# A change to a kernel

A Trainium2 kernel in Tile. Each change is traced through the code before it is run; then its result is given, and at the end why.

## The inputs

From the reference program:

~~~python
D_MODEL = 1024
BATCH = 1
SEQ = 512
DEPTH = 1
GRID_W = 64
CTX_LEN = 256
EPS = 1e-6
N_MOD = 6
SGU_WIDTH = 1024
SGU_CHUNK = 128
SGU_GROUPS = 8
SGU_GROUP_DIM = SGU_WIDTH // SGU_GROUPS
GLA_HEADS = 4
GLA_KEY_DIM = D_MODEL // 2
GLA_VAL_DIM = D_MODEL
GLA_HEAD_K = GLA_KEY_DIM // GLA_HEADS
GLA_HEAD_V = GLA_VAL_DIM // GLA_HEADS
GLA_RANK = 16
GLA_GATE_NORMALIZER = 16.0
GLA_CHUNK = 64
D_FF = 2816
CONV_K = 3
IN_SPLITS = (SGU_WIDTH, SGU_WIDTH, GLA_KEY_DIM, GLA_VAL_DIM, D_MODEL, D_MODEL, GLA_KEY_DIM, GLA_VAL_DIM, 2 * GLA_RANK)
D_IN = sum(IN_SPLITS)
OFF_KVG = sum(IN_SPLITS[:6])
kernel_name = "hybrid_sgu_gla_convglu_prefix_dit"
_drawn_inputs = setup_inputs
def setup_inputs(seed: int = 0) -> dict:
    key = jax.random.key(seed)
    ks = jax.random.split(key, 32)
    def nrm(k, shape, scale):
        return jax.random.normal(k, shape, jnp.float32) * scale
    def gain(k, shape):
        return 1.0 + nrm(k, shape, 0.1)
    D = D_MODEL
    return {
        "x": nrm(ks[0], (BATCH, SEQ, D), 1.0),
        "c": nrm(ks[1], (BATCH, D), 1.0),
        "ctx": nrm(ks[2], (BATCH, CTX_LEN, D), 1.0),
        "c_ctx": nrm(ks[3], (D,), 1.0),
        "w_ada": nrm(ks[4], (DEPTH, D, N_MOD * D), 0.5 * D ** -0.5),
        "b_ada": nrm(ks[5], (DEPTH, N_MOD * D), 0.01),
        "norm1_g": gain(ks[6], (DEPTH, D)),
        "norm2_g": gain(ks[7], (DEPTH, D)),
        "w_in": nrm(ks[8], (DEPTH, D, D_IN), D ** -0.5),
        "sgu_ln_g": gain(ks[9], (DEPTH, SGU_WIDTH)),
        "sgu_ln_b": nrm(ks[10], (DEPTH, SGU_WIDTH), 0.01),
        "sgu_w": nrm(ks[11], (DEPTH, SGU_GROUPS, SGU_CHUNK, SGU_CHUNK), 0.5 * SGU_CHUNK ** -0.5),
        "sgu_b": gain(ks[12], (DEPTH, SGU_GROUPS, SGU_CHUNK)),
        "gla_w2": nrm(ks[13], (DEPTH, 2, GLA_RANK, GLA_KEY_DIM), GLA_RANK ** -0.5),
        "gla_b2": nrm(ks[14], (DEPTH, 2, GLA_KEY_DIM), 0.1),
        "gla_norm_g": gain(ks[15], (DEPTH, GLA_VAL_DIM)),
        "w_br_a": nrm(ks[16], (DEPTH, SGU_WIDTH, D), SGU_WIDTH ** -0.5),
        "w_br_b": nrm(ks[17], (DEPTH, GLA_VAL_DIM, D), GLA_VAL_DIM ** -0.5),
        "w_o": nrm(ks[18], (DEPTH, D, D), D ** -0.5),
        "ffn_w_up": nrm(ks[19], (DEPTH, D, 2 * D_FF), D ** -0.5),
        "ffn_conv_w": nrm(ks[20], (DEPTH, CONV_K, CONV_K, D_FF), 1.0 / CONV_K),
        "ffn_conv_b": nrm(ks[21], (DEPTH, D_FF), 0.01),
        "ffn_w_down": nrm(ks[22], (DEPTH, D_FF, D), D_FF ** -0.5),
        "final_norm_g": gain(ks[23], (D,)),
    }
def setup_inputs(seed=0):
    import zlib
    import numpy as np
    out = dict(_drawn_inputs(seed))
    spreads = {}
    factors = {'ctx': 4.032,
     'c_ctx': 6.136,
     'b_ada': 5.034,
     'sgu_ln_g': 8.0,
     'sgu_ln_b': 64.0,
     'sgu_b': 4.652,
     'gla_w2': 2.708,
     'gla_b2': 8.0,
     'gla_norm_g': 5.028,
     'ffn_conv_b': 31.983}
    for name, (base, spread) in spreads.items():
        noise = np.random.default_rng([zlib.crc32(name.encode()), seed]).standard_normal(out[name].shape)
        drawn = base * np.exp(spread * noise) if base else spread * noise
        out[name] = __import__('jax').numpy.asarray(drawn.astype(out[name].dtype))
    for name, factor in factors.items():
        out[name] = (out[name] * factor).astype(out[name].dtype)
    return out
~~~

## The kernel

This version passes the check below.

~~~python
from contextlib import ExitStack
import concourse.bass as bass
import concourse.tile as tile
from concourse import mybir
from concourse.masks import make_identity
from concourse._compat import with_exitstack
F32 = mybir.dt.float32
F32R = mybir.dt.float32r
BF16 = mybir.dt.bfloat16
U32 = mybir.dt.uint32
AF = mybir.ActivationFunctionType
ALU = mybir.AluOpType
AX = mybir.AxisListType
P = 128
D = 1024
S = 512
LC = 256
KT = 8
NH = 4
FF = 2816
FT = 22
GW = 64
EPS = 1e-6
O_U, O_VS, O_Q, O_R, O_GA, O_GB, O_K, O_V, O_LR = 0, 1024, 2048, 2560, 3584, 4608, 5632, 6144, 7168
HEAP = 44
LATE = 27
AHEAD = 3
@with_exitstack
def backbone_kernel(
    stack: ExitStack,
    tc: tile.TileContext,
    x, c, ctx, c_ctx, w_ada, b_ada, norm1_g, norm2_g, w_in, sgu_ln_g, sgu_ln_b, sgu_w, sgu_b,
    gla_w2, gla_b2, gla_norm_g, w_br_a, w_br_b, w_o, ffn_w_up, ffn_conv_w, ffn_conv_b,
    ffn_w_down, final_norm_g, out,
):
    nc = tc.nc
    V, A, G, T = nc.vector, nc.scalar, nc.gpsimd, nc.tensor
    cp = stack.enter_context(tc.tile_pool(name="cp", bufs=1))
    wp = stack.enter_context(tc.tile_pool(name="wp", bufs=5))
    hp = stack.enter_context(tc.tile_pool(name="hp", bufs=HEAP))
    lp = stack.enter_context(tc.tile_pool(name="lp", bufs=LATE))
    sp = stack.enter_context(tc.tile_pool(name="sp", bufs=8))
    pm = stack.enter_context(tc.tile_pool(name="pm", bufs=4, space=bass.MemoryType.PSUM))
    pg = stack.enter_context(tc.tile_pool(name="pg", bufs=4, space=bass.MemoryType.PSUM))
    cnt = [0]
    def nm(s):
        cnt[0] += 1
        return f"{s}_{cnt[0]}"
    def heap(shape, dt=F32, s="h"):
        return hp.tile(shape, dt, tag="h", name=nm(s))
    def late(shape, dt=F32, s="l"):
        return lp.tile(shape, dt, tag="l", name=nm(s))
    def small(n, s="s"):
        return sp.tile([P, n], F32, tag=f"sm{n}", name=nm(s))
    def mm():
        return pm.tile([P, 512], F32, tag="mm", name=nm("mm"))
    def gl():
        return pg.tile([P, 512], F32, tag="gl", name=nm("gl"))
    def const(shape, s, dt=F32):
        return cp.tile(shape, dt, tag=s, name=s)
    dma = nc.sync.dma_start
    ident = const([P, P], "ident")
    make_identity(nc, ident)
    ones = const([P, P], "ones")
    G.memset(ones, 1.0)
    maskf = const([P, P], "maskf")
    G.affine_select(out=maskf, in_=ones, pattern=[[1, P]], base=0, channel_multiplier=-1,
                    compare_op=ALU.is_ge, fill=0.0)
    maskb = const([P, P], "maskb")
    G.affine_select(out=maskb, in_=ones, pattern=[[-1, P]], base=0, channel_multiplier=1,
                    compare_op=ALU.is_ge, fill=0.0)
    eps_t = const([P, 1], "eps_t")
    G.memset(eps_t, EPS)
    one_t = const([P, 1], "one_t")
    G.memset(one_t, 1.0)
    masks = (maskf.bitcast(U32), maskb.bitcast(U32))
    r8 = lambda ap: ap.rearrange("(a p) -> a p", p=P)
    adma = nc.scalar.dma_start
    A.preload_act_table_set("natural_log_exp_and_others")
    rows_a = late([72, P], s="rows")
    for o, ap in ((0, c[0]), (8, c_ctx), (16, norm1_g[0]), (24, b_ada[0])):
        adma(rows_a[o:o + ap.shape[0] // P, :], r8(ap))
    def tok_load(ap, n, pool):
        tiles = []
        for t in range(n):
            pair = [pool([P, 512], s="xin") for _ in range(2)]
            for hf in range(2):
                dma(pair[hf], ap[t * P:(t + 1) * P, hf * 512:(hf + 1) * 512])
            tiles.append(pair)
        return tiles
    xin = tok_load(x[0], 4, heap)
    specs = []
    def w_cols(w, c0, n=P, k0=0, kn=KT):
        specs.append((w[k0 * P:(k0 + kn) * P, c0:c0 + n].rearrange("(k p) c -> p k c", p=P), kn, n))
    wi = w_in[0]
    FIRST = [(O_LR, 32), (O_Q, P), (O_K, P), (O_K + P, P)]
    for h in range(NH):
        if h >= 2:
            w_cols(wi, O_K + h * P)
        if h >= 1:
            w_cols(wi, O_Q + h * P)
        w_cols(wi, O_V + h * 256, 256, 0, 4)
        w_cols(wi, O_V + h * 256, 256, 4, 4)
    for q in range(4):
        w_cols(wi, O_VS + q * 256, 256, 0, 4)
        w_cols(wi, O_VS + q * 256, 256, 4, 4)
    for j in range(KT):
        w_cols(wi, O_U + j * P)
    for j in range(KT):
        w_cols(wi, O_GA + j * P)
        w_cols(w_br_a[0], j * P)
    for j in range(KT):
        w_cols(wi, O_R + j * P)
    for j in range(KT):
        w_cols(wi, O_GB + j * P)
        w_cols(w_br_b[0], j * P)
    for q in range(4):
        w_cols(w_o[0], q * 256, 256, 0, 4)
        w_cols(w_o[0], q * 256, 256, 4, 4)
    for f in range(FT):
        w_cols(ffn_w_up[0], f * P)
        w_cols(ffn_w_up[0], FF + f * P)
    for half in range(2):
        for k in range(FT // 2):
            w_cols(ffn_w_down[0], half * 512, 512, 2 * k, 2)
    raws, splits = {}, {}
    pos = [0, 0, 0]
    def stream_load(upto):
        while pos[0] < min(upto, len(specs)):
            i = pos[0]
            ap, kn, n = specs[i]
            raw = wp.tile([P, kn, n], F32, tag="raw", name=nm("raw"), bufs=4)
            dma(raw, ap)
            raws[i] = raw
            pos[0] += 1
    def stream_split(upto):
        while pos[1] < min(upto, len(specs)):
            i = pos[1]
            stream_load(i + 1)
            _, kn, n = specs[i]
            raw = raws.pop(i)
            wh = wp.tile([P, kn, n], F32R, tag="wh", name=nm("wh"))
            wl = wp.tile([P, kn, n], F32R, tag="wl", name=nm("wl"))
            A.copy(wh, raw)
            V.tensor_tensor(wl, raw, wh.bitcast(F32), op=ALU.subtract)
            splits[i] = (wh, wl)
            pos[1] += 1
    def weights():
        i = pos[2]
        pos[2] += 1
        stream_split(i + 2)
        stream_load(i + 1 + AHEAD)
        return splits.pop(i)
    GROUPS = (1, 1, 2, 2, 1, 1)
    NG = len(GROUPS)
    G0 = [sum(GROUPS[:i]) for i in range(NG)]
    fw = []
    for i, (c0, n) in enumerate(FIRST):
        wn = 96 if n == 32 else n
        raw = const([P, KT, n], "raw0") if i == 0 else wp.tile([P, KT, n], F32, tag="raw", name=nm("raw"), bufs=4)
        fw.append((raw, wp.tile([P, KT, wn], F32R, tag="wh", name=nm("wh")),
                   wp.tile([P, KT, wn], F32R, tag="wl", name=nm("wl"))))
    def ada_load(g):
        wa = []
        cg = GROUPS[g] * P
        nk = 512 // cg
        for kp in range(KT // nk):
            for kind in range(2):
                t_ = late([P, nk, cg], s="wa")
                c0 = kind * D + G0[g] * P
                dma(t_, w_ada[0, kp * nk * P:(kp + 1) * nk * P, c0:c0 + cg].rearrange("(k p) c -> p k c", p=P))
                wa.append(t_)
        return wa
    def first_load(g):
        for (raw, _, _), (c0, n) in zip(fw, FIRST):
            dma(raw[:, 2 * g:2 * g + 2, :],
                wi[2 * g * P:(2 * g + 2) * P, c0:c0 + n].rearrange("(k p) c -> p k c", p=P))
    was = {0: ada_load(0)}
    first_load(0)
    was[1] = ada_load(1)
    was[2] = ada_load(2)
    first_load(1)
    rows_b = late([40, P], s="rows")
    for o, ap in ((0, norm2_g[0]), (8, sgu_ln_g[0]), (16, sgu_ln_b[0]), (24, gla_norm_g[0])):
        G.dma_start(rows_b[o:o + 8, :], r8(ap))
    G.dma_start(rows_b[32:40, :], gla_b2[0].rearrange("d (h p) -> (d h) p", p=P))
    w2r = []
    for d in range(2):
        raw = late([96, 512], s="w2r")
        G.memset(raw, 0.0)
        for m in range(3):
            G.dma_start(raw[32 * m + 16 * d:32 * m + 16 * d + 16, :], gla_w2[0, d])
        w2r.append(raw)
    bg = []
    def tick(n=1):
        for _ in range(n):
            while bg:
                try:
                    next(bg[0])
                    break
                except StopIteration:
                    bg.pop(0)
    def drain():
        while bg:
            tick()
    def split_act(src, n=512, s="a", lo_pool=heap):
        hi = heap([P, n], F32R, s=s + "h")
        lo = lo_pool([P, n], F32R, s=s + "l")
        V.tensor_copy(hi, src)
        V.tensor_tensor(lo, src, hi.bitcast(F32), op=ALU.subtract)
        return hi, lo
    def prod_cm(ps, w, acts, c0=0, n=512):
        wh, wl = w
        for k in range(KT):
            ah, al = acts[k]
            for i, (a, b) in enumerate(((wh, ah), (wh, al), (wl, ah))):
                T.matmul(ps, a[:, k, :], b[:, c0:c0 + n], start=(k == 0 and i == 0),
                         stop=(k == KT - 1 and i == 2))
    def prod_tm(ps, w2, acts, t):
        for k in range(KT):
            wh, wl = w2[k // 4]
            ah, al = acts[k]
            for i, (a, b) in enumerate(((ah, wh), (ah, wl), (al, wh))):
                T.matmul(ps, a[:, t * P:(t + 1) * P], b[:, k % 4, :], start=(k == 0 and i == 0),
                         stop=(k == KT - 1 and i == 2))
    def rstd_of(ss, n, dim):
        r = small(n, "rstd")
        A.activation(r, ss, AF.Sqrt, bias=eps_t, scale=1.0 / dim)
        V.reciprocal(r, r)
        return r
    def columns(rows, n, name, bank=mm):
        ps = bank()
        T.transpose(ps[:, :n], rows, ident[:n, :n])
        cols_ = const([P, n], name)
        V.tensor_copy(cols_, ps[:, :n])
        return cols_
    vec_a = columns(rows_a, 72, "vec_a")
    cT, n1g, bada = vec_a[:, 0:16], vec_a[:, 16:24], vec_a[:, 24:72]
    warm = mm()
    for i in range(10):
        T.matmul(warm[:, :256], ones, ident.unsqueeze(1).to_broadcast([P, 2, P]), start=True, stop=True)
    wsb = small(1, "warm")
    V.tensor_copy(wsb, warm[:, 0:1])
    sg = small(16, "sg")
    A.activation(sg, cT, AF.Exp, scale=-1.0)
    V.tensor_scalar(sg, sg, 1.0, None, op0=ALU.add)
    V.reciprocal(sg, sg)
    cs = const([P, KT, 32], "cs")
    V.memset(cs, 0.0)
    V.tensor_tensor(cs[:, :, 0], cT[:, 0:8], sg[:, 0:8], op=ALU.mult)
    V.tensor_tensor(cs[:, :, 1], cT[:, 8:16], sg[:, 8:16], op=ALU.mult)
    def rstd_ln(ss, n, dim):
        v, r, t_ = small(n, "v"), small(n, "r"), small(n, "t")
        V.tensor_scalar(v, ss, 1.0 / dim, EPS, op0=ALU.mult, op1=ALU.add)
        A.activation(r, v, AF.Ln)
        A.activation(r, r, AF.Exp, scale=-0.5)
        V.tensor_tensor(t_, r, r, op=ALU.mult)
        V.scalar_tensor_tensor(t_, t_, -0.5, v, op0=ALU.mult, op1=ALU.mult)
        V.scalar_tensor_tensor(r, t_, 1.5, r, op0=ALU.add, op1=ALU.mult)
        return r
    def norm_in(tiles, n):
        ss = small(2 * n, "ss")
        for t in range(n):
            for hf in range(2):
                junk = heap([P, 512], BF16, s="junk")
                ia = A.activation(junk, tiles[t][hf], AF.Square, accum_out=ss[:, hf * n + t:hf * n + t + 1])
        V.tensor_tensor(ss[:, 0:n], ss[:, 0:n], ss[:, n:2 * n], op=ALU.add)
        rs = rstd_ln(ss[:, 0:n], n, D)
        for hf in range(2):
            for t in range(n):
                if t % 3 == 2:
                    A.mul(tiles[t][hf], tiles[t][hf], rs[:, t:t + 1])
                else:
                    iv = V.tensor_scalar(tiles[t][hf], tiles[t][hf], rs[:, t:t + 1], None, op0=ALU.mult)
        return ia, iv
    ia, iv = norm_in(xin, 4)
    selm = const([P, 4], "selm")
    for i in range(4):
        V.tensor_tensor(selm[:, i:i + 1], ident[:, 32 * (i // 2) + i % 2:32 * (i // 2) + i % 2 + 1],
                        ident[:, 64 + 32 * (i // 2) + i % 2:64 + 32 * (i // 2) + i % 2 + 1], op=ALU.add)
    bsc1 = const([P, 8], "bsc1")
    V.tensor_scalar(bsc1, bada[:, 8:16], 1.0, None, op0=ALU.add)
    am, bm_ = const([P, KT, 2], "am"), const([P, KT, 2], "bm")
    def first_split(g):
        ks = slice(2 * g, 2 * g + 2)
        for raw, wh, wl in fw:
            if raw.shape[2] == 32:
                for m in range(3):
                    cm = slice(32 * m, 32 * m + 32)
                    A.copy(wh[:, ks, cm], raw[:, ks, :])
                    V.tensor_tensor(wl[:, ks, cm], raw[:, ks, :], wh[:, ks, cm].bitcast(F32), op=ALU.subtract)
            else:
                A.copy(wh[:, ks, :], raw[:, ks, :])
                V.tensor_tensor(wl[:, ks, :], raw[:, ks, :], wh[:, ks, :].bitcast(F32), op=ALU.subtract)
    hx, hc = [], []
    def ada_group(g, wa):
        ng = GROUPS[g]
        k0, cg = G0[g], ng * P
        nk = 512 // cg
        aps = gl()
        for k in range(KT):
            for kind in range(2):
                j = kind + 2 * (k % 2)
                T.matmul(aps[32 * j:32 * j + 32, :cg], cs[:, k, :], wa[2 * (k // nk) + kind][:, k % nk, :],
                         start=(k < 2), stop=(k >= KT - 2), tile_position=(0, 32 * j))
        xps = []
        for k in range(k0, k0 + ng):
            ps = (mm, gl)[g > 0]()
            for t in range(4):
                T.transpose(ps[:, t * P:(t + 1) * P], xin[t][k // 4][:, (k % 4) * P:(k % 4 + 1) * P], ident)
            xps.append(ps)
        asb = heap([P, cg], s="asb")
        V.tensor_copy(asb, aps[:, :cg])
        sel = gl()
        for b in range(ng):
            T.matmul(sel[:, b * 4:b * 4 + 4], asb[:, b * P:(b + 1) * P], selm, start=True, stop=True)
        sv = sel[:, :4 * ng].rearrange("p (b k r) -> p b k r", b=ng, k=2)
        ks = slice(k0, k0 + ng)
        V.tensor_tensor(am[:, ks, :], sv[:, :, 1, :], bsc1[:, ks].unsqueeze(2).to_broadcast([P, ng, 2]), op=ALU.add)
        V.tensor_tensor(am[:, ks, :], am[:, ks, :], n1g[:, ks].unsqueeze(2).to_broadcast([P, ng, 2]), op=ALU.mult)
        ia = V.tensor_tensor(bm_[:, ks, :], sv[:, :, 0, :], bada[:, ks].unsqueeze(2).to_broadcast([P, ng, 2]), op=ALU.add)
        for k in range(k0, k0 + ng):
            if g == 0:
                with tc.issue_after(ia.ins):
                    first_split(0)
            f = heap([P, S], s="hf")
            A.activation(f, xps[k - k0], AF.Identity, bias=bm_[:, k, 0:1], scale=am[:, k, 0:1])
            hx.append(split_act(f, S, "hx"))
    def ctx_turn(k2):
        ps = gl()
        for kk in range(2):
            k = 2 * k2 + kk
            for t in range(2):
                o = kk * 256 + t * P
                T.transpose(ps[:, o:o + P], cin[t][k // 4][:, (k % 4) * P:(k % 4 + 1) * P], ident)
        return ps
    def ctx_mod(k2, ps):
        f = heap([P, 2, LC], s="hcf")
        hi = heap([P, 2, LC], F32R, s="hch")
        lo = heap([P, 2, LC], F32R, s="hcl")
        for kk in range(2):
            k = 2 * k2 + kk
            A.activation(f[:, kk, :], ps[:, kk * 256:(kk + 1) * 256], AF.Identity, bias=bm_[:, k, 1:2],
                         scale=am[:, k, 1:2])
            hc.append((hi[:, kk, :], lo[:, kk, :]))
        V.tensor_copy(hi, f)
        V.tensor_tensor(lo, f, hi.bitcast(F32), op=ALU.subtract)
    def lr_stack(dst, ps):
        V.tensor_copy(dst, ps)
        V.tensor_tensor(dst[64:96, :], ps[64:96, :], dst[64:96, :].bitcast(F32), op=ALU.subtract)
    QS = float(P) ** -0.5
    kxs, qxs = {}, {}
    def first_out(i):
        if i == 0:
            lr_stack(lrx, fps[0][:96, :])
            return
        store, h = ((qxs, 0), (kxs, 0), (kxs, 1))[i - 1]
        t_ = heap([P, S], s="kq")
        if store is qxs:
            A.mul(t_, fps[i], QS)
        else:
            V.tensor_copy(t_, fps[i])
        store[h] = t_
    ada_group(0, was.pop(0))
    lrx = heap([96, S], F32R, s="lrx")
    fps = [mm() for _ in range(4)]
    for g in range(NG):
        k0, ng = G0[g], GROUPS[g]
        if g + 3 < NG:
            was[g + 3] = ada_load(g + 3)
            if g < 2:
                first_load(g + 2)
        if g == 2:
            cin = tok_load(ctx[0], 2, late)
        if g == 3:
            norm_in(cin, 2)
        if g in (1, 2, 3):
            first_split(g)
        for z_, i in enumerate((0, 1, 2, 3) if g + 1 < NG else (1, 0, 2, 3)):
            raw, wh, wl = fw[i]
            if i == (1 if ng == 1 else 2) and g + 1 < NG:
                ada_group(g + 1, was.pop(g + 1))
            if g == NG - 1:
                cps = ctx_turn(z_)
            n = wh.shape[2]
            for k in range(k0, k0 + ng):
                ah, al = hx[k]
                for z, (a, b) in enumerate(((wh, ah), (wh, al), (wl, ah))):
                    T.matmul(fps[i][:n, :], a[:, k, :], b, start=(k == 0 and z == 0), stop=(k == KT - 1 and z == 2))
            if g == NG - 1:
                first_out(i)
                ctx_mod(z_, cps)
        if g == 3:
            vec_b = columns(rows_b, 40, "vec_b", gl)
    n2g, lng, lnb, gng, b2 = (vec_b[:, 8 * i:8 * i + 8] for i in range(5))
    w2s = []
    for d in range(2):
        raw = w2r[d]
        st = late([96, 512], F32R, s="w2s")
        V.tensor_copy(st, raw)
        V.tensor_tensor(st[32:64, :], raw[32:64, :], st[32:64, :].bitcast(F32), op=ALU.subtract)
        w2s.append(st)
    pmask = []
    for d in range(2):
        t_ = late([P, 4, P], s="pmask")
        G.memset(t_, 0.0)
        pmask.append(t_)
    lrc = heap([96, LC], F32R, s="lrc")
    o_tok = []
    oss = const([P, NH, 4], "oss")
    heads = [dict() for _ in range(NH)]
    def gate_col(h):
        return ([b2[:, d * 4 + h:d * 4 + h + 1] for d in range(2)],
                [w2s[d][:, h * P:(h + 1) * P] for d in range(2)])
    def step_zc(h):
        S_ = heads[h]
        bcol, wz = gate_col(h)
        zc = gl()
        for d in range(2):
            T.matmul(zc[:, d * LC:(d + 1) * LC], wz[d], lrc, start=True, stop=True)
        l = heap([P, 2, LC], s="lc")
        m = heap([P, 2, LC], s="mc")
        for d in range(2):
            zd = zc[:, d * LC:(d + 1) * LC]
            A.activation(l[:, d, :], zd, AF.Abs, bias=bcol[d])
            V.tensor_scalar(m[:, d, :], zd, bcol[d], 0.0, op0=ALU.add, op1=ALU.min)
        A.activation(l, l, AF.Exp, scale=-1.0)
        A.activation(l, l, AF.Ln, bias=one_t)
        for d in range(2):
            suf = heap([P, LC + 1], s="suf")
            if d == 0:
                V.memset(suf[:, LC:LC + 1], 0.0)
                V.tensor_tensor_scan(suf[:, LC - 1::-1], m[:, 0, ::-1], l[:, 0, ::-1], 0.0, op0=ALU.add,
                                     op1=ALU.subtract)
                e_in = suf[:, 1:LC + 1]
            else:
                V.memset(suf[:, 0:1], 0.0)
                V.tensor_tensor_scan(suf[:, 1:LC + 1], m[:, 1, :], l[:, 1, :], 0.0, op0=ALU.add, op1=ALU.subtract)
                e_in = suf[:, 0:LC]
            A.activation(l[:, d, :], e_in, AF.Exp, scale=1.0 / 16)
        S_["ec"] = l
    def step_zx(h):
        S_ = heads[h]
        bcol, wz = gate_col(h)
        zx = []
        for d in range(2):
            z = gl()
            T.matmul(z, wz[d], lrx, start=True, stop=True)
            zx.append(z)
        lx, mx = [], []
        for d in range(2):
            l_ = heap([P, 4, P], s="lx")
            A.activation(l_, zx[d], AF.Abs, bias=bcol[d])
            m_ = heap([P, 4, P], s="mx")
            V.tensor_scalar(m_, zx[d], bcol[d], 0.0, op0=ALU.add, op1=ALU.min)
            lx.append(l_)
            mx.append(m_)
        for t_ in lx:
            A.activation(t_, t_, AF.Exp, scale=-1.0)
        for t_ in lx:
            A.activation(t_, t_, AF.Ln, bias=one_t)
        S_["dec"], S_["eq"], S_["ek"] = [], [], []
        for d in range(2):
            bc = heap([P, 4, P], s="bc")
            for i in range(4):
                r = slice(None, None, 1 if d == 0 else -1)
                V.tensor_tensor_scan(bc[:, i, r], mx[d][:, i, r], lx[d][:, i, r], 0.0, op0=ALU.add, op1=ALU.subtract)
            mid, last = (63, 127) if d == 0 else (64, 0)
            bmid, blast = bc[:, :, mid], bc[:, :, last]
            dec = small(4, "dec")
            V.tensor_tensor(dec, blast, bmid, op=ALU.subtract)
            if d == 0:
                V.tensor_tensor(dec[:, 0:3], dec[:, 0:3], bc[:, 1:4, mid], op=ALU.add)
                V.tensor_copy(dec[:, 3:4], bc[:, 0, mid:mid + 1])
            else:
                V.tensor_tensor(dec[:, 1:4], dec[:, 1:4], bc[:, 0:3, mid], op=ALU.add)
                V.tensor_copy(dec[:, 0:1], bc[:, 3, mid:mid + 1])
            V.tensor_tensor(mx[d], bc, bmid.unsqueeze(2).to_broadcast([P, 4, P]), op=ALU.subtract)
            A.activation(dec, dec, AF.Exp, scale=1.0 / 16)
            A.activation(lx[d], mx[d], AF.Exp, scale=1.0 / 16)
            A.activation(bc, mx[d], AF.Exp, scale=-1.0 / 16)
            S_["dec"].append(dec)
            S_["eq"].append(lx[d])
            S_["ek"].append(bc)
    def step_decay(h, kx, qx, kc):
        S_ = heads[h]
        v4 = lambda ap: ap.rearrange("p (i t) -> p i t", i=4)
        S_["q"], S_["k"] = [], []
        for d in range(2):
            V.tensor_tensor(S_["ek"][d], v4(kx), S_["ek"][d], op=ALU.mult)
            V.tensor_tensor(S_["eq"][d], v4(qx), S_["eq"][d], op=ALU.mult)
            S_["k"].append(S_["ek"][d])
            S_["q"].append(S_["eq"][d])
        V.tensor_tensor(S_["ec"], S_["ec"], kc.unsqueeze(1).to_broadcast([P, 2, LC]), op=ALU.mult)
    def mm3(ps, a, b, start, stop):
        for z, (p_, q_) in enumerate(((a[0], b[0]), (a[0], b[1]), (a[1], b[0]))):
            T.matmul(ps, p_, q_, start=(start and z == 0), stop=(stop and z == 2))
    def split_ps(hi, lo, ps):
        A.copy(hi, ps)
        V.tensor_tensor(lo, ps, hi.bitcast(F32), op=ALU.subtract)
    def step_transpose(h):
        S_ = heads[h]
        tp = gl()
        for d in range(2):
            for t in range(2):
                T.transpose(tp[:, (2 * d + t) * P:(2 * d + t + 1) * P], S_["ec"][:, d, t * P:(t + 1) * P], ident)
        S_["kcT"] = [heap([P, 4, P], F32R, s="kcT") for _ in range(2)]
        split_ps(*S_["kcT"], tp)
        S_["kT"] = []
        for d in range(2):
            lo_ = d
            tp = gl()
            for i in range(lo_, lo_ + 3):
                T.transpose(tp[:, i * P:(i + 1) * P], S_["k"][d][:, i, :], ident)
            kT = [heap([P, 4, P], F32R, s="kT") for _ in range(2)]
            split_ps(*(z[:, lo_:lo_ + 3, :] for z in kT),
                     tp[:, lo_ * P:(lo_ + 3) * P].rearrange("p (i t) -> p i t", t=P))
            S_["kT"].append(kT)
    def step_scores(h):
        S_ = heads[h]
        for d in range(2):
            sc = gl()
            for i in range(4):
                T.matmul(sc[:, i * P:(i + 1) * P], S_["k"][d][:, i, :], S_["q"][d][:, i, :], start=True, stop=True)
            V.copy_predicated(pmask[d], masks[d].unsqueeze(1).to_broadcast([P, 4, P]),
                              sc.rearrange("p (i t) -> p i t", i=4))
        pt = heap([P, 512], s="pt")
        V.tensor_tensor(pt.rearrange("p (i t) -> p i t", i=4), pmask[0], pmask[1], op=ALU.add)
        S_["pt"] = split_act(pt, s="pt")
    def step_s0(h):
        S_ = heads[h]
        S_["st"] = []
        for d in range(2):
            s0 = gl()
            for t in range(2):
                mm3(s0[:, :256], [z[:, 2 * d + t, :] for z in S_["kcT"]], [z[:, t, :] for z in S_["vc"]],
                    t == 0, t == 1)
            st = [heap([P, 2, 256], s="st"), heap([P, 2, 256], s="st")]
            S_["st"].append([st[i // 2][:, i % 2, :] for i in range(4)])
            f = 3 if d == 0 else 0
            A.activation(S_["st"][d][0 if d == 0 else 3], s0[:, :256], AF.Copy, scale=S_["dec"][d][:, f:f + 1])
    def step_u(h):
        S_ = heads[h]
        for n in range(3):
            for d in range(2):
                i, j = (n, n + 1) if d == 0 else (3 - n, 2 - n)
                u = gl()
                mm3(u[:, :256], [z[:, i, :] for z in S_["kT"][d]], [z[:, i % 2, :] for z in S_["vx"][i // 2]],
                    True, True)
                tmp = heap([P, 256], s="stt")
                V.tensor_tensor(tmp, u[:, :256], S_["st"][d][i], op=ALU.add)
                V.tensor_scalar(S_["st"][d][j], tmp, S_["dec"][d][:, i:i + 1], None, op0=ALU.mult)
    def step_o(h, part):
        S_ = heads[h]
        if part == 0:
            S_["o"] = [late([P, 2, 256], s="o"), late([P, 2, 256], s="o")]
            o_tok.append(S_["o"])
        for i in ((1, 2), (0, 3))[part]:
            po = gl()
            oc = po[:, :256]
            for d in range(2):
                T.matmul(oc, S_["q"][d][:, i, :], S_["st"][d][i], start=(d == 0), stop=False)
            mm3(oc, [z[:, i * P:(i + 1) * P] for z in S_["pt"]], [z[:, i % 2, :] for z in S_["vx"][i // 2]],
                False, True)
            V.tensor_copy(S_["o"][i // 2][:, i % 2, :], oc)
            junk = heap([P, 256], BF16, s="junk")
            A.activation(junk, oc, AF.Square, accum_out=oss[:, h, i:i + 1])
        if part == 1:
            S_.clear()
    hooks = []
    def hook():
        if hooks:
            f = hooks.pop(0)
            f[0](*f[1:])
    kcs = {}
    def ctx_k(h, w):
        ps = mm()
        prod_cm(ps[:, :LC], w, hc, 0, LC)
        kcs[h] = heap([P, LC], s="kc")
        A.copy(kcs[h], ps[:, :LC])
    def v_start(h):
        heads[h]["vx"] = [[late([P, 2, 256], F32R, s="vx") for _ in range(2)] for _ in range(2)]
        heads[h]["vc"] = [late([P, 2, 256], F32R, s="vc") for _ in range(2)]
        return weights(), weights()
    def v_unit(h, w2, t):
        ps = mm()
        prod_tm(ps[:, :256], w2, hx if t < 4 else hc, t % 4)
        dst = heads[h]["vx"][t // 2] if t < 4 else heads[h]["vc"]
        split_ps(*(z[:, t % 2, :] for z in dst), ps[:, :256])
    def after(h):
        f = [(step_s0, h), (step_u, h)] + ([(step_zx, h + 2), (step_zc, h + 2)] if h + 2 < NH else [])
        return f + [(step_o, h, 0), (step_o, h, 1)]
    step_zx(0)
    w2 = v_start(0)
    for t in range(4):
        v_unit(0, w2, t)
    ps = mm()
    prod_cm(ps[:96, :LC], fw[0][1:], hc, 0, LC)
    lr_stack(lrc, ps[:96, :LC])
    for h in range(2):
        ctx_k(h, fw[h + 2][1:])
        if h == 0:
            step_zc(0)
    v_unit(0, w2, 4)
    step_decay(0, kxs.pop(0), qxs.pop(0), kcs.pop(0))
    step_zx(1)
    v_unit(0, w2, 5)
    step_zc(1)
    hooks += [(step_transpose, 0), (step_scores, 0)] + after(0)
    for h in range(1, NH):
        for store in (kxs, qxs):
            if h not in store:
                w = weights()
                ps = mm()
                prod_cm(ps, w, hx)
                store[h] = heap([P, S], s="kq")
                if store is qxs:
                    A.mul(store[h], ps, QS)
                else:
                    V.tensor_copy(store[h], ps)
                hook()
                if store is kxs:
                    ctx_k(h, w)
                    hook()
        step_decay(h, kxs.pop(h), qxs.pop(h), kcs.pop(h))
        w2 = v_start(h)
        hooks += [(step_transpose, h), (step_scores, h)]
        for t in range(6):
            v_unit(h, w2, t)
            hook()
        while hooks:
            hook()
        hooks += after(h)
    sw = [late([P, 4, P], s="sw") for _ in range(2)]
    swT = [heap([P, 4, P], s="swT") for _ in range(2)]
    for i in range(2):
        dma(sw[i], sgu_w[0, 4 * i:4 * i + 4].rearrange("g p q -> p g q"))
    sgb = [heap([P, 4, P], s="sgb") for _ in range(2)]
    for i in range(2):
        dma(sgb[i], sgu_b[0:1, 4 * i:4 * i + 4, :].rearrange("o g p -> o (g p)").to_broadcast([P, 512]))
    def sgu_turn(i):
        ps = gl()
        for g in range(4):
            T.transpose(ps[:, g * P:(g + 1) * P], sw[i][:, g, :], ident)
        V.tensor_copy(swT[i], ps)
    def sgu_bias(i):
        ps = gl()
        T.matmul(ps, ones, swT[i], start=True, stop=True)
        for g in range(4):
            V.scalar_tensor_tensor(sgb[i][:, g, :], ps[:, g * P:(g + 1) * P],
                                   lnb[:, 4 * i + g:4 * i + g + 1], sgb[i][:, g, :], op0=ALU.mult, op1=ALU.add)
    hooks += [(sgu_turn, 0), (sgu_turn, 1), (sgu_bias, 0), (sgu_bias, 1)]
    vsn = [heap([P, 4, P], s="vsn") for _ in range(8)]
    vraw = []
    stats = const([P, 4, 4, 6], "stats")
    def vs_view(q, t):
        return vraw[q][t // 2][:, t % 2, :]
    for q in range(4):
        w2 = (weights(), weights())
        vraw.append([late([P, 2, 256], s="vr") for _ in range(2)])
        for t in range(4):
            ps = mm()
            prod_tm(ps[:, :256], w2, hx, t)
            A.activation(vs_view(q, t), ps[:, :256], AF.Gelu)
            V.bn_stats(stats[:, t, q, :], vs_view(q, t))
            hook()
    mv = const([P, 4, 2], "mv")
    for t in range(4):
        V.bn_aggr(mv[:, t, :], stats[:, t, :, :])
    var = const([P, 5, 4], "var")
    V.tensor_scalar(var[:, 1:5, :], oss, 1.0 / 256, None, op0=ALU.mult)
    V.tensor_copy(var[:, 0, :], mv[:, :, 1])
    A.activation(var, var, AF.Sqrt, bias=eps_t, scale=1.0)
    V.reciprocal(var, var)
    vrs, ors = var[:, 0, :], var[:, 1:5, :]
    for q in range(4):
        for t in range(4):
            for g in range(2):
                V.tensor_scalar(vsn[2 * q + g][:, t, :], vs_view(q, t)[:, g * P:(g + 1) * P], mv[:, t, 0:1],
                                vrs[:, t:t + 1], op0=ALU.subtract, op1=ALU.mult)
    o_t = []
    def o_scale(h):
        for t in range(4):
            ov = o_tok[h][t // 2][:, t % 2, :]
            V.tensor_scalar(ov, ov, ors[:, h, t:t + 1], None, op0=ALU.mult)
    def o_turn(h):
        for hv in range(2):
            ps = gl()
            for t in range(4):
                T.transpose(ps[:, t * P:(t + 1) * P], o_tok[h][t // 2][:, t % 2, hv * P:(hv + 1) * P], ident)
            t_ = late([P, S], s="ot")
            j = 2 * h + hv
            A.mul(t_, ps, gng[:, j:j + 1])
            o_t.append(t_)
    bc_g = {}
    cols = {}
    def ada2():
        for part in range(2):
            acc = []
            for j in range(4):
                a_ = late([P, 512], s="acc")
                G.memset(a_, 0.0)
                c0 = 2048 + part * 2048 + j * 512
                dma(a_[0:1, :], b_ada[0:1, c0:c0 + 512])
                acc.append(a_)
            for k in range(KT):
                for j in range(4):
                    c0 = 2048 + part * 2048 + j * 512
                    w_ = late([P, 512], s="wa2")
                    dma(w_, w_ada[0, k * P:(k + 1) * P, c0:c0 + 512])
                    V.scalar_tensor_tensor(acc[j], w_, cs[:, k, 0:1], acc[j], op0=ALU.mult, op1=ALU.add)
                    yield
            for j in range(4):
                ps = gl()
                ah, al = split_act(acc[j], s="acc")
                T.matmul(ps, ones_r, ah, start=True, stop=False)
                T.matmul(ps, ones_r, al, start=False, stop=True)
                kind = ("g1", "sh", "sc", "g2")[part * 2 + j // 2]
                if kind in ("g1", "g2"):
                    t_ = late([P, 512], s=kind)
                    A.copy(t_, ps)
                    bc_g[kind, j % 2] = t_
                else:
                    t_ = heap([P, 4, P], s="dg")
                    V.tensor_tensor(t_, ps.rearrange("p (b r) -> p b r", b=4),
                                    ident.unsqueeze(1).to_broadcast([P, 4, P]), op=ALU.mult)
                    if kind not in cols:
                        cols[kind] = const([P, 8], "col_" + kind)
                    V.reduce_sum(cols[kind][:, (j % 2) * 4:(j % 2) * 4 + 4], t_, axis=AX.X)
                yield
    bg.append(ada2())
    ones_r = const([P, P], "ones_r", F32R)
    V.tensor_copy(ones_r, ones)
    a_act = []
    def sgu_part(j, ug):
        ps = gl()
        for t in range(4):
            T.matmul(ps[:, t * P:(t + 1) * P], vsn[j][:, t, :], swT[j // 4][:, j % 4, :], start=True, stop=True)
        s_ = heap([P, 4, P], s="sg")
        V.scalar_tensor_tensor(s_, ps.rearrange("p (t r) -> p t r", t=4), lng[:, j:j + 1],
                               sgb[j // 4][:, j % 4, :].unsqueeze(1).to_broadcast([P, 4, P]), op0=ALU.mult, op1=ALU.add)
        V.tensor_tensor(ug, s_.rearrange("p t r -> p (t r)"), ug, op=ALU.mult)
        a_act.append(split_act(ug, s="a"))
    prev = None
    for j in range(KT):
        w = weights()
        ps = mm()
        prod_cm(ps, w, hx)
        ug = heap([P, S], s="ug")
        A.activation(ug, ps, AF.Gelu)
        if prev is not None:
            sgu_part(*prev)
        prev = (j, ug)
        if j < NH:
            o_scale(j)
        if 0 < j <= NH:
            o_turn(j - 1)
        tick(2)
    sgu_part(*prev)
    t1, ob = [], []
    for j in range(KT):
        w = weights()
        ps = mm()
        prod_cm(ps, w, hx)
        sga = late([P, S], s="t1")
        A.activation(sga, ps, AF.Sigmoid)
        tick(2)
        w = weights()
        ps = mm()
        prod_cm(ps, w, a_act)
        V.tensor_tensor(sga, ps, sga, op=ALU.mult)
        t1.append(sga)
        tick(2)
    for j in range(KT):
        w = weights()
        ps = mm()
        prod_cm(ps, w, hx)
        sr = heap([P, S], s="sr")
        A.activation(sr, ps, AF.Sigmoid)
        V.tensor_tensor(sr, o_t[j], sr, op=ALU.mult)
        V.tensor_tensor(sr, ps, sr, op=ALU.mult)
        ob.append(split_act(sr, s="ob"))
        tick(2)
    mg = []
    for j in range(KT):
        w = weights()
        ps = mm()
        prod_cm(ps, w, hx)
        sgb_ = heap([P, S], s="sgb")
        A.activation(sgb_, ps, AF.Sigmoid)
        tick(2)
        w = weights()
        ps = mm()
        prod_cm(ps, w, ob)
        V.tensor_tensor(sgb_, ps, sgb_, op=ALU.mult)
        V.tensor_tensor(sgb_, sgb_, t1[j], op=ALU.add)
        mg.append(split_act(sgb_, s="mg", lo_pool=late))
        tick(2)
    drain()
    am2 = const([P, 8], "am2")
    V.tensor_scalar(am2, cols["sc"], 1.0, None, op0=ALU.add)
    V.tensor_tensor(am2, am2, n2g, op=ALU.mult)
    bm2 = cols["sh"]
    x1 = []
    for t in range(4):
        row = []
        for hf in range(2):
            t_ = late([P, 512], s="x1")
            dma(t_, x[0, t * P:(t + 1) * P, hf * 512:(hf + 1) * 512])
            row.append(t_)
        x1.append(row)
    crow = [late([110, P], s="crow") for _ in range(2)]
    cw = ffn_conv_w[0].rearrange("a b (f p) -> (a b f) p", p=P)
    dma(crow[0], cw[0:110])
    dma(crow[1][0:88, :], cw[110:198])
    dma(crow[1][88:110, :], r8(ffn_conv_b[0]))
    ccol = const([P, 220], "ccol")
    for i in range(2):
        ps = gl()
        T.transpose(ps[:, :110], crow[i], ident[:110, :110])
        V.tensor_copy(ccol[:, i * 110:(i + 1) * 110], ps[:, :110])
    ss2 = const([P, 4, 4], "ss2")
    h2 = [(heap([P, S], F32R, s="h2h"), heap([P, S], F32R, s="h2l")) for _ in range(KT)]
    def norm2_tok(t):
        s_ = small(1, "n2s")
        V.reduce_sum(s_, ss2[:, t, :], axis=AX.X)
        r = rstd_of(s_, 1, D)
        xs = [heap([P, 512], s="xs") for _ in range(2)]
        for hf in range(2):
            V.tensor_scalar(xs[hf], x1[t][hf], r, None, op0=ALU.mult)
        return xs
    xs_t = []
    def norm2_half(hf):
        for k2 in range(4):
            ps = gl()
            for kk in range(2):
                k = 2 * k2 + kk
                for tt in range(2):
                    o = kk * 256 + tt * P
                    T.transpose(ps[:, o:o + P], xs_t[2 * hf + tt][k // 4][:, (k % 4) * P:(k % 4 + 1) * P], ident)
            f = heap([P, 512], s="h2f")
            for kk in range(2):
                k = 2 * k2 + kk
                fk = f[:, kk * 256:(kk + 1) * 256]
                A.activation(fk, ps[:, kk * 256:(kk + 1) * 256], AF.Identity, bias=bm2[:, k:k + 1],
                             scale=am2[:, k:k + 1])
                hh, hl = (z[:, hf * 256:(hf + 1) * 256] for z in h2[k])
                V.tensor_copy(hh, fk)
                V.tensor_tensor(hl, fk, hh.bitcast(F32), op=ALU.subtract)
    for q in range(4):
        w2 = (weights(), weights())
        for t in range(4):
            ps = mm()
            prod_tm(ps[:, :256], w2, mg, t)
            xv = x1[t][q // 2][:, (q % 2) * 256:(q % 2) * 256 + 256]
            gv = bc_g["g1", q // 2][:, (q % 2) * 256:(q % 2) * 256 + 256]
            tmp = late([P, 256], s="yt")
            V.tensor_tensor(tmp, ps[:, :256], gv, op=ALU.mult)
            V.tensor_tensor(xv, xv, tmp, op=ALU.add)
            A.activation(tmp, xv, AF.Square, accum_out=ss2[:, t, q:q + 1])
            if q == 3:
                xs_t.append(norm2_tok(t))
                if t % 2 == 1:
                    norm2_half(t // 2)
    gact = []
    def conv_part(f, pa, pv):
        wcol = lambda tap: ccol[:, tap * FT + f:tap * FT + f + 1]
        a_ = heap([P, 8, GW], s="ca")
        A.copy(a_, pa)
        acc = heap([P, 8, GW], s="cacc")
        A.activation(acc, pa, AF.Identity, bias=ccol[:, 198 + f:199 + f], scale=wcol(4))
        for tap in (0, 1, 2, 3, 5, 6, 7, 8):
            dy, dx = tap // 3 - 1, tap % 3 - 1
            r0, r1 = max(0, -dy), 8 - max(0, dy)
            c0, c1 = max(0, -dx), GW - max(0, dx)
            o = acc[:, r0:r1, c0:c1]
            V.scalar_tensor_tensor(o, a_[:, r0 + dy:r1 + dy, c0 + dx:c1 + dx], wcol(tap), o, op0=ALU.mult, op1=ALU.add)
        A.activation(acc, acc, AF.Gelu)
        V.tensor_tensor(acc, acc, pv.rearrange("p (r w) -> p r w", w=GW), op=ALU.mult)
        gact.append(acc)
    for f in range(0, 2):
        pass
    ws = [weights() for _ in range(4)]
    pss = [mm() for _ in range(4)]
    for hf in range(2):
        for i in range(4):
            prod_cm(pss[i][:, hf * 256:(hf + 1) * 256], ws[i], h2, hf * 256, 256)
    conv_part(0, pss[0], pss[1])
    conv_part(1, pss[2], pss[3])
    for f in range(2, FT):
        pa = mm()
        prod_cm(pa, weights(), h2)
        pv = mm()
        prod_cm(pv, weights(), h2)
        conv_part(f, pa, pv)
    fng = []
    for hf in range(2):
        t_ = late([P, 512], s="fng")
        dma(t_, final_norm_g[hf * 512:(hf + 1) * 512].unsqueeze(0).to_broadcast([P, 512]))
        fng.append(t_)
    gs = []
    ss3 = const([P, 4, 3], "ss3")
    xg = []
    def down(ps, g, w, kk, t, c0, n, first, last):
        gh, gl_ = g
        wh, wl = w
        for i, (a, b) in enumerate(((gh, wh), (gh, wl), (gl_, wh))):
            T.matmul(ps, a[:, t * P:(t + 1) * P], b[:, kk, c0:c0 + n], start=(first and i == 0),
                     stop=(last and i == 2))
    TAIL = 6
    def out_step(pv, hf, t, c0, n, part):
        tmp = late([P, n], s="yt")
        xv = x1[t][hf][:, c0:c0 + n]
        V.tensor_tensor(tmp, pv, bc_g["g2", hf][:, c0:c0 + n], op=ALU.mult)
        V.tensor_tensor(xv, xv, tmp, op=ALU.add)
        A.activation(tmp, xv, AF.Square, accum_out=ss3[:, t, part:part + 1])
    V.memset(ss3, 0.0)
    for hf in range(2):
        if hf == 0:
            pss = [[(mm(), 0, 512)] for _ in range(4)]
        else:
            pss = [[(gl(), 0, 512)] for _ in range(3)] + [[(gl(), 0, 256), (mm(), 256, 256)]]
        for kc_ in range((FT - TAIL) // 2):
            w = weights()
            for kk in range(2):
                k = 2 * kc_ + kk
                if hf == 0:
                    gs.append(split_act(gact[k].rearrange("p r w -> p (r w)"), s="g"))
                for t in range(4):
                    for ps, c0, n in pss[t]:
                        down(ps[:, :n], gs[k], w, kk, t, c0, n, k == 0, False)
        wl3 = [weights() for _ in range(TAIL // 2)]
        if hf == 0:
            for k in range(FT - TAIL, FT):
                gs.append(split_act(gact[k].rearrange("p r w -> p (r w)"), s="g", lo_pool=late))
        for t in range(4):
            for i, (ps, c0, n) in enumerate(pss[t]):
                for k in range(FT - TAIL, FT):
                    down(ps[:, :n], gs[k], wl3[(k - FT + TAIL) // 2], k % 2, t, c0, n, False, k == FT - 1)
                out_step(ps[:, :n], hf, t, c0, n, hf + i)
            if hf == 0:
                xg.append(late([P, 512], s="xg"))
                V.tensor_tensor(xg[t], x1[t][0], fng[0], op=ALU.mult)
            else:
                s_ = small(1, "n3s")
                V.reduce_sum(s_, ss3[:, t, :], axis=AX.X)
                r = rstd_of(s_, 1, D)
                A.mul(xg[t], xg[t], r)
                adma(out[0, t * P:(t + 1) * P, 0:512], xg[t])
                V.scalar_tensor_tensor(x1[t][1], x1[t][1], r, fng[1], op0=ALU.mult, op1=ALU.mult)
                dma(out[0, t * P:(t + 1) * P, 512:1024], x1[t][1])
_INS = ['x', 'c', 'ctx', 'c_ctx', 'w_ada', 'b_ada', 'norm1_g', 'norm2_g', 'w_in', 'sgu_ln_g', 'sgu_ln_b', 'sgu_w',
        'sgu_b', 'gla_w2', 'gla_b2', 'gla_norm_g', 'w_br_a', 'w_br_b', 'w_o', 'ffn_w_up', 'ffn_conv_w', 'ffn_conv_b',
        'ffn_w_down', 'final_norm_g']
_OUTS = [((1, 512, 1024), 'float32')]
def kernel(**inputs):
    import numpy as _np
    import concourse.bacc as _bacc
    import concourse.tile as _tile
    from concourse import mybir as _mybir
    from concourse.bass_utils import run_bass_kernel_spmd as _run
    nc = _bacc.Bacc("TRN2", target_bir_lowering=False, num_devices=1)
    arrays, args = {}, []
    for name in _INS:
        a = _np.ascontiguousarray(inputs[name])
        arrays[f"in_{name}_dram"] = a
        args.append(nc.dram_tensor(f"in_{name}_dram", a.shape, _mybir.dt.from_np(a.dtype), kind="ExternalInput").ap())
    for i, (shape, dtype) in enumerate(_OUTS):
        dt = _mybir.dt.from_np(_np.dtype(dtype))
        args.append(nc.dram_tensor(f"out_{i}_dram", shape, dt, kind="ExternalOutput").ap())
    with _tile.TileContext(nc) as tc:
        backbone_kernel(tc, *args)
    r = _run(nc, [arrays], core_ids=[0])
    got = tuple(r.results[0][f"out_{i}_dram"] for i in range(len(_OUTS)))
    return got[0]
~~~

## The check

Each version is built for the chip and then run in the instruction-level simulator with its race detector on. The run must end, and the outputs must be finite and agree with the reference within bounds. A version can fail by a data race, a semaphore race, a deadlock, NaN or inf, wrong values, a read of memory that it has not written, or a refusal by the build. The simulator fills memory that was never written with NaN and refuses most reads of bytes that still belong to an earlier tile. Tile gives a tile its slot at its first write; tiles of one tag take their slots in the order in which the code first writes them, while other ready work may be reordered; a deadlock over slots is found when the kernel is built.

## Change 1, to the kernel above

~~~diff
--- before.py
+++ after.py
@@ -527,6 +527,10 @@
         pt = heap([P, 512], s="pt")
         V.tensor_tensor(pt.rearrange("p (i t) -> p i t", i=4), pmask[0], pmask[1], op=ALU.add)
         S_["pt"] = split_act(pt, s="pt")
+        S_["qs"] = [split_act(z.rearrange("p i t -> p (i t)"), s="q") for z in S_["q"]]
+    def split_st(pair, raw):
+        V.tensor_copy(pair[0], raw)
+        V.tensor_tensor(pair[1], raw, pair[0].bitcast(F32), op=ALU.subtract)
     def step_s0(h):
         S_ = heads[h]
         S_["st"] = []
@@ -535,10 +539,13 @@
             for t in range(2):
                 mm3(s0[:, :256], [z[:, 2 * d + t, :] for z in S_["kcT"]], [z[:, t, :] for z in S_["vc"]],
                     t == 0, t == 1)
-            st = [heap([P, 2, 256], s="st"), heap([P, 2, 256], s="st")]
-            S_["st"].append([st[i // 2][:, i % 2, :] for i in range(4)])
+            st = [[heap([P, 2, 256], F32R, s="st") for _ in range(2)] for _ in range(2)]
+            S_["st"].append([[z[:, i % 2, :] for z in st[i // 2]] for i in range(4)])
             f = 3 if d == 0 else 0
-            A.activation(S_["st"][d][0 if d == 0 else 3], s0[:, :256], AF.Copy, scale=S_["dec"][d][:, f:f + 1])
+            raw = heap([P, 256], s="stt")
+            A.activation(raw, s0[:, :256], AF.Copy, scale=S_["dec"][d][:, f:f + 1])
+            S_["raw", d] = raw
+            split_st(S_["st"][d][0 if d == 0 else 3], raw)
     def step_u(h):
         S_ = heads[h]
         for n in range(3):
@@ -547,9 +554,11 @@
                 u = gl()
                 mm3(u[:, :256], [z[:, i, :] for z in S_["kT"][d]], [z[:, i % 2, :] for z in S_["vx"][i // 2]],
                     True, True)
-                tmp = heap([P, 256], s="stt")
-                V.tensor_tensor(tmp, u[:, :256], S_["st"][d][i], op=ALU.add)
-                V.tensor_scalar(S_["st"][d][j], tmp, S_["dec"][d][:, i:i + 1], None, op0=ALU.mult)
+                raw = heap([P, 256], s="stt")
+                V.tensor_tensor(raw, u[:, :256], S_["raw", d], op=ALU.add)
+                V.tensor_scalar(raw, raw, S_["dec"][d][:, i:i + 1], None, op0=ALU.mult)
+                S_["raw", d] = raw
+                split_st(S_["st"][d][j], raw)
     def step_o(h, part):
         S_ = heads[h]
         if part == 0:
@@ -559,7 +568,7 @@
             po = gl()
             oc = po[:, :256]
             for d in range(2):
-                T.matmul(oc, S_["q"][d][:, i, :], S_["st"][d][i], start=(d == 0), stop=False)
+                mm3(oc, [z[:, i * P:(i + 1) * P] for z in S_["qs"][d]], S_["st"][d][i], d == 0, False)
             mm3(oc, [z[:, i * P:(i + 1) * P] for z in S_["pt"]], [z[:, i % 2, :] for z in S_["vx"][i // 2]],
                 False, True)
             V.tensor_copy(S_["o"][i // 2][:, i % 2, :], oc)
~~~

### Trace

1. The hunks, in order:
 - `step_scores`: adds `S_["qs"]`, two `split_act` calls, so four tiles [P,512] F32R in pool `hp`, tag "h". A helper `split_st` is added (two V instructions).
 - `step_s0`: the states become hi/lo pairs, four F32R [P,2,256] tiles per direction instead of two, plus a `raw` [P,256] tile, tag "h", kept in `S_["raw", d]`.
 - `step_u`: `tmp` becomes `raw`, scaled in place, kept for the next trip, then split into the pair for j.
 - `step_o`: one matmul per direction becomes `mm3` over `qs` and the state pair. PSUM bank `po`, tag "gl", is unchanged.

2. Operand legality. `split_act(z.rearrange("p i t -> p (i t)"))` reads a [P,4,P] F32 tile as [P,512], the shape of its outputs. `split_st` copies [P,256] F32 into [P,256] F32R and subtracts from SBUF sources; all operands start at partition 0, so no two-quadrant input arises. `mm3` takes F32R on both sides. This closes clean.

3. PSUM flags in `step_o`. For d=0, `mm3(..., True, False)` sets start only at z=0. For d=1 start is False. The `pt` product ends with stop=True at z=2. So there is one start, then 8 accumulating matmuls, in one bank. The Trainium skill's PSUM page says a first matmul clears the bits and the rest accumulate. The group is well formed.

4. Names and order of writes. `S_["raw", d]` is written in `step_s0` before `step_u(h)` by `after(h)`. In `step_u`, n=0, d=0: i=0, j=1, raw0 read, pair 1 written. n=2: i=2, j=3. For d=1: i=3,2,1, j=2,1,0. All four pairs of each direction are written before `step_o`. `S_["q"]` is still defined when `qs` is formed. No value is missing.

5. Slots. Tag "h" has `HEAP = 44` slots and no space growth, so the question is how many of its tiles must live at once. Long-lived tiles through the head loop:
 - `hx`: 8 x 2 = 16, read by later products down to the gates.
 - `hc`: `ctx_mod` makes hi and lo for 4 values of k2 = 8, read by `ctx_k` and `v_unit` of heads 2 and 3.
 - `lrx`, `lrc`: 2, read by `step_zx(2)`, `step_zc(2)` and head 3.
 Total 26, leaving 18.

6. Entering the loop at h=1, head 0 holds eq 2, ek 2, ec 1; head 1 the same 5; plus kx1, kc1: 26+5+5+2 = 38. q1 makes 39. The first hook is `step_transpose(0)`: ec0 is read by the transposes and freed (38), `kcT` +2 = 40, `kT` +4 = 44. It fits exactly. `step_decay(1, ...)` works in place and frees kx1, q1, kc1: 41.

7. `step_scores(0)`, unchanged part: the score matmuls read ek0, which frees 2 (39); `pt` 40, its split 42, `pt` freed 41. New part: d=0 hi and lo 43, eq0[0] freed 42; d=1 hi and lo 44, eq0[1] freed 43. The new lines still fit here. Held: base 26, head 1's 5, kcT 2, kT 4, pt pair 2, qs 4 = 43.

8. `step_s0(0)`, d=0: `raw` is first written by the activation, 44. `split_st` then needs a slot for hi: a 45th. Can other ready work free one? The d=1 `s0` matmuls need only a "gl" bank and the existing kcT, so they may go ahead and release kcT: 42. Then hi and lo give 44. So this place alone is not a proof of a stop.

9. d=1 `raw` is next in the order of first writes and needs a 45th slot. Which of the 44 can go? They are base 26, head 1's 5, kT 4, pt pair 2, qs 4, raw d0 1, state pair d0 2.
 - raw d0 is read by `V.tensor_tensor(raw, u[:, :256], S_["raw", d], op=ALU.add)`, whose output is a later "h" tile.
 - kT of d=0 is last read at n=2, the fifth `u = gl()`. s0 of d=1 holds a bank until its activation runs, so three banks of the four remain for `u`, and each `u` is emptied only by a write to a later "h" tile. The fifth cannot start.
 - pt, qs and the state pair are read in `step_o`, after these first writes.
 - head 1's ec is read by `step_transpose(1)`, whose `gl()` tiles come after those of `step_u` and `step_o`.
 - base tiles have readers in heads 2 and 3.
 Nothing frees a slot.

10. Is the conclusion sensitive to reordering? Take a looser bound. By n=1 of `step_u` all 8 state tiles of head 0 have been first written, and none can go before `step_o`. With qs 4 and pt 2 that is 14, plus 26 base and head 1's 5 = 45, already above 44 with kT and `raw` left out. No schedule that keeps first writes in order fits it.

11. The same count on the earlier code, as a check on the method: in `step_u` it held 26 + 5 + kT 4 + pt 2 + eq 2 = 39; at n=1, d=1 there were 4 state tiles and one `tmp`: 44. It fits with nothing spare, so the count agrees with `HEAP = 44` having worked. The change adds 2 (qs over eq), 4 (lo states) and the retained raws.

12. Other places. `lp` and `wp` gain no tiles. The bf16 `junk` in `step_o` is unchanged. Numerically the added splitting keeps the three leading products, so values would not be a concern if it ran. No cross-engine access escapes the tile tracking.

13. Weighing: operands, flags and written values close. The slot count does not: head 0's `step_s0`, with `raw` of d=1, waits for a slot whose release depends on instructions behind that same write. This is certain on every ordering and is met while the schedule is being built, before any numbers exist. The forecast is a deadlock over the slots of tag "h".

Verdict before the run: it deadlocks (chance of passing: 3 in 100).

### Result

The version deadlocked.

~~~text
DeadlockException: Deadlock detected!
Tile gl_278_1419 (needed by I-1420, InstMatmult from kernel.py::497) is waiting for a slot of tag 'gl' of pool 'pg' (bufs=4); all of that tag's slots are held by gl_265_1350, gl_272_1392, gl_274_1401, gl_276_1410.
Tile stt_270_1361 (needed by I-1362, InstActivation from kernel.py::546) is waiting for a slot of tag 'h' of pool 'hp' (bufs=44); all of that tag's slots are held by bc_212_1102, bc_214_1115, hch_143_707, hch_147_724, hch_152_741, hch_157_758, hcl_144_708, hcl_148_725, hcl_153_742, hcl_158_759, hxh_112_529, hxh_115_535, hxh_130_629, hxh_138_683, hxh_61_293, hxh_81_356, hxh_93_433, hxh_96_439, hxl_113_530, hxl_116_536, hxl_131_630, hxl_139_684, hxl_62_294, hxl_82_357, hxl_94_434, hxl_97_440, kT_231_1220, kT_232_1221, kT_234_1228, kT_235_1229, lc_218_1158, lrc_163_774, lrx_63_297, lx_208_1090, l [cut]
Tile wh_475_2437 (needed by I-2439, InstTensorCopy from kernel.py::144) is waiting for a slot of tag 'wh' of pool 'wp' (bufs=5); all of that tag's slots are held by wh_361_1837, wh_382_1923, wh_385_1929, wh_427_2221, wh_458_2365.
Tile mm_394_1981 (needed by I-1982, InstMatmult from kernel.py::224) is waiting for a slot of tag 'mm' of pool 'pm' (bufs=4); all of that tag's slots are held by mm_333_1699, mm_347_1756, mm_364_1843, mm_388_1935.
Tile raw_525_2711 (needed by I-2712, InstDMACopy from kernel.py::133) is waiting for a slot of tag 'raw' of pool 'wp' (bufs=4); all of that tag's slots are held by raw_429_2225, raw_460_2369, raw_477_2441, raw_480_2447.
If the tiles on a line above must be live at the same time, raise bufs= for their tag or give some of them another tag.
  line 980, in kernel: with _tile.TileContext(nc) as tc:
~~~

## Trying a fix

Step 9 found this: `stt_270`, the d=1 `raw` of `step_s0`, finds all 44 "h" slots held, and `gl_278` waits behind it. The repair must cut live "h" tiles without growing either pool; `lp` has spare slots during the heads.

~~~diff
--- before.py
+++ after.py
@@ -428,5 +428,5 @@
         A.activation(l, l, AF.Ln, bias=one_t)
         for d in range(2):
-            suf = heap([P, LC + 1], s="suf")
+            suf = late([P, LC + 1], s="suf")
             if d == 0:
                 V.memset(suf[:, LC:LC + 1], 0.0)
@@ -527,6 +527,6 @@
         pt = heap([P, 512], s="pt")
         V.tensor_tensor(pt.rearrange("p (i t) -> p i t", i=4), pmask[0], pmask[1], op=ALU.add)
-        S_["pt"] = split_act(pt, s="pt")
-        S_["qs"] = [split_act(z.rearrange("p i t -> p (i t)"), s="q") for z in S_["q"]]
+        S_["pt"] = split_act(pt, s="pt", lo_pool=late)
+        S_["qs"] = [split_act(z.rearrange("p i t -> p (i t)"), s="q", lo_pool=late) for z in S_["q"]]
     def split_st(pair, raw):
         V.tensor_copy(pair[0], raw)
@@ -535,4 +535,5 @@
         S_ = heads[h]
         S_["st"] = []
+        raws_ = heap([P, 2, 256], s="stt")
         for d in range(2):
             s0 = gl()
@@ -540,8 +541,8 @@
                 mm3(s0[:, :256], [z[:, 2 * d + t, :] for z in S_["kcT"]], [z[:, t, :] for z in S_["vc"]],
                     t == 0, t == 1)
-            st = [[heap([P, 2, 256], F32R, s="st") for _ in range(2)] for _ in range(2)]
+            st = [[pool([P, 2, 256], F32R, s="st") for pool in (heap, late)] for _ in range(2)]
             S_["st"].append([[z[:, i % 2, :] for z in st[i // 2]] for i in range(4)])
             f = 3 if d == 0 else 0
-            raw = heap([P, 256], s="stt")
+            raw = raws_[:, d, :]
             A.activation(raw, s0[:, :256], AF.Copy, scale=S_["dec"][d][:, f:f + 1])
             S_["raw", d] = raw
@@ -555,8 +556,7 @@
                 mm3(u[:, :256], [z[:, i, :] for z in S_["kT"][d]], [z[:, i % 2, :] for z in S_["vx"][i // 2]],
                     True, True)
-                raw = heap([P, 256], s="stt")
-                V.tensor_tensor(raw, u[:, :256], S_["raw", d], op=ALU.add)
+                raw = S_["raw", d]
+                V.tensor_tensor(raw, u[:, :256], raw, op=ALU.add)
                 V.tensor_scalar(raw, raw, S_["dec"][d][:, i:i + 1], None, op0=ALU.mult)
-                S_["raw", d] = raw
                 split_st(S_["st"][d][j], raw)
     def step_o(h, part):
~~~

Both raw states share one tile updated in place, and the low halves of states, queries and `pt` move to tag "l". Head 0 then peaks at 43 heap tiles in `step_u` and 44 in `step_zc(2)`, with `suf` moved too. Tag "l" peaks near 23 of 27. In heads 2 and 3 the heap count still relies on `u` matmuls and `step_decay` running ahead, as the earlier code did. A miscount there is the main risk. Chance of passing: 85 in 100.

The patched version passed the check.

The run confirms that the slots suffice and the values agree; the patched version was not run on a chip. The patch cures the fault and keeps every split. It gives up spare "l" slots and separate `raw` tiles per step. The forecast's "In heads 2 and 3" is too wide. The trip `h = 2` does rely on it: in code order `step_u(1)` would hold 45 tiles there. By the trip `h = 3` `lrx` and `lrc` are free, so `step_u(2)`, which runs in it, peaks at 43. Moving `kcT` is another place; no hunk was tested alone.

## Why change 1 failed

The rule that decides the case is the check's own: Tile gives a slot at a tile's first write, and first writes within a tag keep the code's order. Before the change, a step's `tmp` was free once its scaled sum was stored, each direction had only two state tiles, and the scores left `eq` in place instead of a pair. That kept this stretch of head 0 within `HEAP`.

On a chip. The build stops while the instructions are being ordered, so no program exists and nothing reaches a chip.

The trace in hindsight. Steps 9 and 10 decide it. Step 9 gives the count at the blocked write and shows why no holder can be released. Step 10 gives a bound that leaves `kT` and `raw` out.

The result settles the doubt of step 8: the blocked tile is the later `raw`, so the `s0` matmuls of d=1 did run early, as that step allowed.

Step 11's count holds for head 0's `step_u`. It is not the tightest place of the earlier code: in `step_zc(2)`, taken in code order, 39 tiles plus the four that `step_zx(2)` leaves, then `l`, `m` and `suf`, make 46. The earlier code got through because `step_o` matmuls can run ahead and release state tiles. The patched version brings that place to 44 in code order.

To carry over. When a change adds hi/lo splits or keeps a running value in a shared tag, list the tag's live tiles at each first write, old or new, made while the added tiles live. Then test whether any holder's last reader can run without a later first write in that tag or a PSUM bank that is itself waiting on one.
